# A change to a kernel

A Trainium2 kernel in raw Bass. Each change is traced through the code before it is run; then its result is given, and at the end why.

## The inputs

From the reference program:

~~~python
D_MODEL = 2048
BATCH = 1
SEQ = 256
DEPTH = 1
MEM_LEN = 256
MIX_W = D_MODEL
LRU_W = MIX_W // 4
LRU_BLOCKS = 4
LRU_CONV = 4
LRU_C = 8.0
ML_W = 3 * MIX_W // 8
ML_HEADS = 4
ML_DH = ML_W // ML_HEADS
ML_QKV_BLOCK = 4
ML_CONV = 4
ML_CHUNK = 128
MO_W = MIX_W - LRU_W - ML_W
MO_HEADS = 6
MO_DH = MO_W // MO_HEADS
MOBA_BLOCK = 256
MOBA_TOPK = 3
MOBA_Q_CHUNK = 16
XA_HEADS = 4
XA_DH = 128
XA_W = XA_HEADS * XA_DH
RMS_EPS = 1e-6
LN_EPS = 1e-5
NEG_INF = -1e30
SPLIT_SIZES = (LRU_W, LRU_W, ML_W, ML_W, ML_W, ML_HEADS, ML_HEADS, MO_W, MO_W, MO_W, MO_W)
IN_COLS = sum(SPLIT_SIZES)
SPLIT_POINTS = tuple(int(v) for v in np.cumsum(SPLIT_SIZES)[:-1])
DEPTH_2 = 2
GRID_W = 64
CTX_LEN = 256
N_MIXERS = 2
N_POOL_LAYERS = (DEPTH_2 + N_MIXERS - 1) // N_MIXERS
N_MLA_LAYERS = DEPTH_2 // N_MIXERS
POOL_WIDTH = D_MODEL
POOL_GROUPS = 4
POOL_GROUP_DIM = POOL_WIDTH // POOL_GROUPS
POOL_WINDOWS = (2, 4, 8, 16)
MLA_HEADS = 16
Q_LORA_RANK = 512
KV_LORA_RANK = 512
Q_BLOCK = 128
def setup_inputs(seed=0):
    out = dict(first_inputs(seed))
    for name, value in second_inputs(seed + 1).items():
        if name != "x":
            out[name + "_2"] = value
    return out
def setup_inputs(seed=0):
    import zlib
    import numpy as np
    out = dict(_drawn_inputs(seed))
    spreads = {}
    factors = {'mix_norm_g': 2.87,
     'lru_ba': 8.0,
     'lru_bx': 8.0,
     'ml_conv_b': 5.031,
     'ml_bi': 64.0,
     'ml_norm_g': 7.864,
     'xa_norm_g': 8.0,
     'mem_norm_g': 8.0,
     'ada_b_2': 3.274,
     'pool_b_grp_2': 8.0,
     'mla_q_norm_2': 3.429}
    for name, (base, spread) in spreads.items():
        noise = np.random.default_rng([zlib.crc32(name.encode()), seed]).standard_normal(out[name].shape)
        drawn = base * np.exp(spread * noise) if base else spread * noise
        out[name] = jnp.asarray(drawn.astype(out[name].dtype))
    for name, factor in factors.items():
        out[name] = (out[name] * factor).astype(out[name].dtype)
    return out
~~~

## The kernel

This version passes the check below. Parts that the changes do not touch are left out, as marked.

~~~python
from contextlib import ExitStack
import numpy as np
import concourse.bass as bass
from concourse import mybir
F32 = mybir.dt.float32
F32R = mybir.dt.float32r
ACT = mybir.ActivationFunctionType
ALU = mybir.AluOpType
AX = mybir.AxisListType
P = 128
T = 256
D = 2048
KD = D // P
GW = 512
KC = 4
# ... lines 16 to 19 left out
    def __init__(self, name, w, chunks, groups, tiles, seqs, kind, k_groups=1, stride=GW, width=None, pack=None,
                 half=0, src="xs", dest=None, col0=0, korder=None, banks=8):
        self.name, self.w = name, w
        self.chunks = chunks
        self.groups = groups
        self.tiles = tiles
        self.seqs = seqs
# ... lines 27 to 34 left out
        self.korder = korder or list(range(chunks))
# ... lines 36 to 45 left out
        p.chunk0, p.tile0 = chunk, tile
        p.freed = "act" if p.kind in ("copy1", "copy2", "grp", "gain1", "gain2") else "dve"
        p.free0 = count[p.freed]
        chunk += p.chunks * p.groups
        tile += (p.tiles - 1) * p.groups
        p.bank, p.bank_wait = {}, {}
# ... lines 52 to 87 left out
XAK, XAV = 32, 36
# ... lines 89 to 99 left out
    def inc(self, ins, *key):
        self.done += 1
        assert self.order[key] == self.done, (key, self.order[key], self.done)
        ins.then_inc(self.sem, 1)
        if self.chain:
            self.chain.wait_ge(self.sem, self.done)
    def wait(self, eng, *key):
        eng.wait_ge(self.sem, self.order[key])
def build(nc, a, out):
# ... lines 109 to 112 left out
    kv = Product("kv", wkv, 4, 2, 4, 1, "copy1", half=1, dest=XAK, banks=5)
# ... lines 114 to 120 left out
    pu = [Product(f"pu{g}", pw_in, 4, 1, 4, 2, "copy2", dest=("pool_u", g), col0=g * GW, banks=6) for g in range(4)]
    pg = [Product(f"pg{g}", a["pool_w_grp_2"][0][g], 1, 1, 4, 2, "grp", src="ps", dest=("y", 4 * g), banks=6) for g in range(4)]
    pgate = [Product(f"pgate{g}", pw_in, 4, 1, 4, 2, "gate2", dest=("y", 4 * g), col0=D + g * GW, banks=6) for g in range(4)]
    po = Product("po", pw_out, 4, 4, 4, 2, "gain2", src="mixed", dest=("y", 0), korder=[3, 2, 1, 0], banks=6)
    ckv = Product("ckv", mw_in, 4, 1, 4, 2, "copy2", dest=("y", 4), col0=GW, banks=6)
    kr = Product("kr", mw_in, 4, 1, 1, 2, "copy2", dest=("kr", 0), col0=2 * GW, width=64, pack="twice", banks=6)
    cq = Product("cq", mw_in, 4, 1, 4, 1, "copy1", dest=[32, 34, 36, 38], banks=6)
# ... lines 128 to 131 left out
    KV_SETS = [[32, 34, 36, 38], [40, 67, 42, 69]]
    uq = [Product(f"uq{j}", mw_uq, 1, 1, 3, 1, "copy1", half=1, width=384, pack="heads", col0=384 * j, dest=Q_SETS[j % 2], banks=4)
          for j in range(8)]
    ukv = [Product(f"ukv{j}", mw_ukv, 1, 1, 4, 2, "copy2", src="ps", col0=GW * j, dest=KV_SETS[j % 2], banks=4) for j in range(8)]
    mo = Product("mo", mw_out, 4, 4, 2, 1, "token", width=GW, banks=4)
    pool_chain = [pu[3], pu[2], pg[3], pu[1], pg[2], pu[0], pg[1], pgate[3], pg[0], pgate[2], pgate[1], pgate[0], po]
    products = [kv, win_a, win_b, win_c, mixa, mixo, xq, xo] + pool_chain + [cq, mg01, ckv, kr, mg23]
    for j in range(8):
        products += [uq[j], ukv[j]]
# ... lines 141 to 153 stand in the diff
            n = SPARSE[p].get(key[1:], 0) if p in SPARSE else ada.get(p, 0)
            UNITS[key] = list(range(unit, unit + n))
            unit += n
        if p is cq:
            assert unit == 160
    assert unit == 4 * 48
    ctx = ExitStack()
    with ctx:
# ... lines 162 to 166 left out
        def steps(name, order):
            st = Steps(sem(name), order)
            all_steps.append((name, st))
            return st
        BIG = sb("big", [P, NB, T])
        XS_AT = nc.sbuf_base
        XS = sb("operand", [P, KD, 2, 2 * T], F32R)
        PS_AT = nc.sbuf_base
        PS = sb("operand_small", [P, KC, 2, 2 * T], F32R)
# ... lines 176 to 178 left out
        HI = sb("w_high", [P, 2, KC, GW], F32R)
        LO = sb("w_low", [P, 2, KC, GW], F32R)
# ... lines 181 to 193 left out
        MODS = sb("modulations", [P, 6, KD])
        SC = sb("silu_c", [P, 2, KD])
        ident = sb("ident", [P, P])
        ones = sb("ones", [P, P])
        RST = sb("rstd", [P, T])
        small = sb("small", [P, 64])
        EPS = small[:, 60:61]
        EPSLN = small[:, 61:62]
        EPSSQ = small[:, 62:63]
        PB = [ctx.enter_context(nc.psum_tensor(f"bank{i}", [P, 512], F32)) for i in range(8)]
        raw_ready = [[sem(f"raw_ready{n}{h}") for h in range(2)] for n in range(2)]
        hi_ready, lo_ready, chunk_done, tile_done = sem("hi_ready"), sem("lo_ready"), sem("chunk_done"), sem("tile_done")
        dve_freed, act_freed = sem("bank_freed_dve"), sem("bank_freed_act")
# ... lines 207 to 218 left out
        def spare(n):
            return XSF[:, n // 2, n % 2, T:2 * T]
# ... lines 221 to 223 left out
        def sp_chunk(sp, p, i, j):
            c = p.chunk0 + p.chunks * i + j
            slot = c % 2
            cols = slice(p.col0 + p.stride * i, p.col0 + p.stride * i + p.width)
            for h in range(2):
                if c >= 2:
                    sp.wait_ge(lo_ready, 2 * (c - 2) + h + 1)
                row = (p.korder[j] * KC + 2 * h) * P
                src = p.w[row:row + 2 * P, cols].rearrange("(k p) n -> p k n", p=P)
                sp.dma_start(RAW[:, slot, 2 * h:2 * h + 2, 0:p.width], src).then_inc(raw_ready[slot][h], 16)
        def links(u):
            return 4 * u if u <= 160 else 640 + 2 * (u - 160)
        def sp_unit(sp, u):
            part, us = u % 8, u % 2
# ... lines 238 to 256 left out
        def act_high(act, p, i, j):
            c = p.chunk0 + p.chunks * i + j
            slot = c % 2
            for h in range(2):
                act.wait_ge(raw_ready[slot][h], 16 * (c // 2 + 1))
                if c >= 2:
                    act.wait_ge(chunk_done, 2 * (c - 2) + h + 1)
                ks = slice(2 * h, 2 * h + 2)
                for view in packed(p):
                    ins = nc.scalar.activation(view(HI[:, slot, ks, :], False), view(RAW[:, slot, ks, :], True), ACT.Copy)
                ins.then_inc(hi_ready, 1)
        def dve_low(dve, p, i, j):
            c = p.chunk0 + p.chunks * i + j
            slot = c % 2
            for h in range(2):
                dve.wait_ge(hi_ready, 2 * c + h + 1)
                ks = slice(2 * h, 2 * h + 2)
                for view in packed(p):
                    ins = nc.vector.tensor_sub(view(LO[:, slot, ks, :], False), view(RAW[:, slot, ks, :], True),
                                               view(HI[:, slot, ks, :], False).bitcast(F32))
                ins.then_inc(lo_ready, 1)
        def wait_tile(eng, p, i, n):
            if n < p.tiles - 1:
                eng.wait_ge(tile_done, p.tile0 + n + 1 + (p.tiles - 1) * i)
            else:
                eng.wait_ge(chunk_done, 2 * (p.chunk0 + p.chunks + p.chunks * i))
        def dest_ap(p, i, n):
            if isinstance(p.dest, list):
                if p.seqs == 1:
                    return tile(p.dest[p.tiles * i + n])
                return BIG[:, p.dest[n]:p.dest[n] + 2, :].rearrange("p a t -> p (a t)")
            if isinstance(p.dest, tuple):
                where, t0 = p.dest
                if where == "pool_u":
                    return UPAD[:, n]
                if where == "kr":
                    return KRT[:, :]
                base = YT0 + 2 * (t0 + n)
                if isinstance(i, int):
                    base += 2 * p.tiles * i
                    return BIG[:, base:base + 2, :].rearrange("p a t -> p (a t)")
                return BIG[:, bass.ds(base + 2 * p.tiles * i, 2), :].rearrange("p a t -> p (a t)")
            base = p.dest + n
            if isinstance(i, int):
                return BIG[:, base + p.tiles * i, :]
            return BIG[:, bass.ds(base + p.tiles * i, 1), :].rearrange("p a t -> p (a t)")
        def act_evac(act, p, i, only=None):
            for n in range(p.tiles) if only is None else [only]:
                if p.kind == "copy1":
                    wait_tile(act, p, i, n)
                    nc.scalar.activation(dest_ap(p, i, n), PB[p.bank[i, n]][:, 0:T], ACT.Copy).then_inc(act_freed, 1)
                elif p.kind == "copy2":
                    wait_tile(act, p, i, n)
                    src = PB[p.bank[i, n]][:, :]
                    d = dest_ap(p, i, n)
                    if p.dest[0] == "pool_u":
                        if p.dest[1] < 3:
                            act.wait_ge(split_lo, splits[f"pp{p.dest[1] + 1}"] + n + 1)
                        src = src.rearrange("p (s t) -> p s t", s=2)
                        d = d[:, :, 8:8 + T]
                    nc.scalar.activation(d, src, ACT.Copy).then_inc(act_freed, 1)
                elif p.kind == "grp":
                    wait_tile(act, p, i, n)
                    k = p.dest[1] + n
                    if p is pg[0]:
                        act.wait_ge(resid, pgate[3].steps0 + n + 1)
                    nc.scalar.activation(dest_ap(p, i, n), PB[p.bank[i, n]][:, :], ACT.Identity,
                                         bias=PBS[:, k:k + 1], scale=V["pool_s"][:, k:k + 1]).then_inc(act_freed, 1)
                elif p.kind == "gain2":
                    wait_tile(act, p, i, n)
                    k, d, bank = 4 * i + n, dest_ap(p, i, n), PB[p.bank[i, n]]
                    if k == 0:
                        act.wait_ge(md, GATES0)
                    for q in range(2):
                        nc.scalar.activation(d[:, q * T:(q + 1) * T], bank[:, q * T:(q + 1) * T], ACT.Copy,
                                             scale=MODS[:, 4 + q, k:k + 1])
                    if k >= 3:
                        po_dve.wait(act, "s", k - 2)
                    nc.scalar.activation(ACC2 if k == 0 else SQ2[k % 2], bank[:, :], ACT.Square).then_inc(act_freed, 1)
                elif p.kind == "gate1":
                    wait_tile(act, p, i, n)
                    nc.scalar.activation(dest_ap(p, i, n), PB[p.bank[i, n]][:, 0:T], ACT.Sigmoid).then_inc(gate_ready, 1)
                elif p.kind == "gate2":
                    wait_tile(act, p, i, n)
                    if p is pgate[2]:
                        act.wait_ge(split_lo, splits["pp0"] + 4)
                    elif p is not pgate[3]:
                        act.wait_ge(resid, p.steps0 - 4 + n + 1)
                    nc.scalar.activation(GT(p, n), PB[p.bank[i, n]][:, :], ACT.Sigmoid).then_inc(gate_ready, 1)
        def dve_evac(dve, p, i, only=None):
            for n in range(p.tiles) if only is None else [only]:
                d = dest_ap(p, i, n)
                if p.kind == "sum1":
                    wait_tile(dve, p, i, n)
                    both = PB[p.bank[i, n]][:, :].rearrange("p (s t) -> p t s", s=2)
                    nc.vector.tensor_reduce(d, both, AX.X, ALU.add).then_inc(dve_freed, 1)
# ... lines 353 to 355 left out
                elif p.kind == "add1":
                    wait_tile(dve, p, i, n | 1 if p.banks == 2 else n)
                    nc.vector.tensor_tensor(d, own_half(p, PB[p.bank[i, n]], n), d, ALU.add).then_inc(dve_freed, 1)
# ... lines 359 to 361 left out
                elif p.kind == "gate2":
                    dve.wait_ge(gate_ready, p.gate0 + n + 1)
                    nc.vector.tensor_tensor(GT(p, n), GT(p, n), PB[p.bank[i, n]][:, :], ALU.mult).then_inc(dve_freed, 1)
                    dve.wait_ge(dve_freed, p.free0 + n + 1)
                    nc.vector.tensor_tensor(d, GT(p, n), d, ALU.mult).then_inc(resid, 1)
        def dve_unit(dve, u):
            part, us = u % 8, u % 2
# ... lines 369 to 372 left out
            for k in range(2):
                for v in range(sides):
                    if part == 0 and k == 0:
                        ins = nc.vector.tensor_scalar(ACC[:, v], ARAW[:, us, k], SC[:, v, 0:1], None, ALU.mult)
                    else:
                        dve.wait_ge(ada_link, links(u) + sides * k + v + 1 - sides)
                        ins = nc.vector.scalar_tensor_tensor(ACC[:, v], ARAW[:, us, k],
                                                             SC[:, v, 2 * part + k:2 * part + k + 1], ACC[:, v],
                                                             ALU.mult, ALU.add)
# ... lines 382 to 385 left out
        def pe_ada(pe, b):
            pe.wait_ge(ada_link, links(8 * (b + 1)))
            if b in (8, 13):
                pe.wait_ge(rows_moved, 1 if b == 8 else 2)
            layer, m = divmod(b, 12)
            if b >= 20:
                ins = pe.matmul(PB[3][:, :], ones[:, :], ACC[:, 0, :], start=True, stop=True)
            else:
                for v in range(2):
                    r = 24 * layer + 12 * v + m
# ... lines 396 to 403 stand in the diff
            act.wait_ge(ada_summed, slabs)
            nc.scalar.activation(ROWS[turn], PB[4][0:48, :], ACT.Copy).then_inc(rows_moved, 1)
        halves = lambda ap: ap.rearrange("p (s t) -> p s t", s=2)
        GATE = [XSF[:, 4 + q, :, T:2 * T] for q in range(4)]
        GATE_BIAS = [XSF[:, 8 + q, :, T:2 * T] for q in range(4)]
        GATE_GAIN = [XSF[:, 12 + q, :, T:2 * T] for q in range(4)]
        gate_dve = steps("gate_rows_dve", [(x, q) for q in range(4) for x in ("b", "g")])
        def pool_gate_rows(pool):
            pool.wait_ge(chunk_done, 2 * (mg23.chunk0 + mg23.chunks * mg23.groups))
            for q in range(4):
                bias = a["ada_b_2"][1:2, 2 * D + GW * q:2 * D + GW * (q + 1)]
                gain = a["post_norm_2"][1:2, GW * q:GW * (q + 1)]
                pool.dma_start(GATE_BIAS[q], halves(bias).to_broadcast([P, 2, T])).then_inc(gate_rows_in, 16)
# ... lines 417 to 431 left out
        def pe_block(pe, p, i, j, n, k):
            slot = (p.chunk0 + p.chunks * i + j) % 2
            bank = PB[p.bank[i, n]]
            kk = p.korder[j] * KC + k
            hi, lo = HI[:, slot, k, n * P:(n + 1) * P], LO[:, slot, k, n * P:(n + 1) * P]
            first, last = j == 0 and k == 0, j == p.chunks - 1 and k == KC - 1
            if p.seqs == 1:
                x, out_ = (XS if p.src == "xs" else PS)[:, kk, :, p.half * T:(p.half + 1) * T], own_half(p, bank, n)
                first = first and not (p.banks == 2 and n % 2)
            elif p.src == "mixed":
                x, out_ = PS[:, kk - 12] if kk >= 12 else XS[:, kk], bank[:, :]
            else:
                x, out_ = (XS if p.src == "xs" else PS)[:, kk], bank[:, :]
# ... lines 445 to 450 left out
        def pe_bank(pe, p, i, n):
            if p.bank_wait[i, n]:
                pe.wait_ge(freed[p.bank_wait[i, n][0]], p.bank_wait[i, n][1])
        def pe_chunk(pe, p, i, j, slab=None):
            c = p.chunk0 + p.chunks * i + j
            for h in range(2):
                pe.wait_ge(lo_ready, 2 * c + h + 1)
                for n in range(p.tiles):
                    if j == 0 and h == 0:
                        pe_bank(pe, p, i, n)
                    for k in (2 * h, 2 * h + 1):
                        ins = pe_block(pe, p, i, j, n, k)
                    if n == p.tiles - 1:
                        ins.then_inc(chunk_done, 1)
                    elif h == 1 and j == p.chunks - 1:
                        ins.then_inc(tile_done, 1)
            if slab is not None:
                pe_ada(pe, slab)
        def pe_half(pe, p, j, seq, tiles, last):
            c = p.chunk0 + j
            for h in range(2):
                pe.wait_ge(lo_ready, 2 * c + h + 1)
                for n in tiles:
                    if seq and h == 0:
                        pe_bank(pe, p, 0, n)
                    for k in (2 * h, 2 * h + 1):
                        slot, kk = c % 2, p.korder[j] * KC + k
                        hi, lo = HI[:, slot, k, n * P:(n + 1) * P], LO[:, slot, k, n * P:(n + 1) * P]
                        x, out_ = XS[:, kk, :, seq * T:(seq + 1) * T], PB[p.bank[0, n]][:, seq * T:(seq + 1) * T]
# ... lines 480 to 482 left out
                if last and n == p.tiles - 1:
                    ins.then_inc(chunk_done, 1)
        def pe_tile(pe, p, n):
            if n == 0:
                pe.wait_ge(lo_ready, 2 * p.chunk0 + 1)
            pe_bank(pe, p, 0, n)
            for k in range(KC):
                if n == 0 and k == 2:
                    pe.wait_ge(lo_ready, 2 * p.chunk0 + 2)
                ins = pe_block(pe, p, 0, 0, n, k)
            if n == p.tiles - 1:
                ins.then_inc(chunk_done, 2)
            else:
                ins.then_inc(tile_done, 1)
# ... lines 497 to 505 left out
        def slab_after(p, i, j):
            done = [u // 8 for u in UNITS[p.name, i, j] if u % 8 == 7]
            return done[0] if done else None
# ... lines 509 to 544 left out
        def pe_product(pe, p, ready=None):
# ... lines 546 to 555 left out
        def sp_turn(sp, q, src):
            for part in range(4):
                cols = slice(512 * part, 512 * (part + 1))
                sp.dma_start(tok(q)[:, :, cols], src[:, cols].rearrange("(a p) f -> p a f", p=P)).then_inc(tok_in[q][part], 16)
        def pe_turn(pe, q, kk):
            n, banks = 8 * q + kk, TURNED_BANK[q]
            pe.wait_ge(tok_in[q][kk // 2], 16)
# ... lines 563 to 568 left out
        def act_turn(act, q, kk):
            banks = TURNED_BANK[q]
            act.wait_ge(tr_done, 8 * q + kk + 1)
            d = BIG[:, XDEST[q] + 2 * kk:XDEST[q] + 2 * kk + 2, :].rearrange("p k t -> p (k t)")
            nc.scalar.activation(d, PB[banks[kk % len(banks)]][:, :], ACT.Copy).then_inc(tr_free, 1)
# ... lines 574 to 580 left out
        def act_norm_high(act, n, first=0, last=None):
            for k in range(first, n["nk"] if last is None else last):
                act.wait_ge(hf_ready, n["hf0"] + k + 1)
                if n["shift"] is None:
                    nc.scalar.activation(n["dst"](k, 0), hf_tile(n, k), ACT.Copy).then_inc(xh_ready, 1)
                else:
                    nc.scalar.activation(n["dst"](k, 0), hf_tile(n, k), ACT.Identity, bias=n["shift"](k)).then_inc(xh_ready, 1)
        def dve_operand(dve, n, first, last):
            def low(k):
                dve.wait_ge(xh_ready, n["xh0"] + k + 1)
                hf, hi, lo = hf_tile(n, k), n["dst"](k, 0).bitcast(F32), n["dst"](k, 1)
                if n["shift"] is None:
                    nc.vector.tensor_sub(lo, hf, hi).then_inc(xs_ready, 1)
                else:
                    nc.vector.scalar_tensor_tensor(lo, hf, n["shift"](k), hi, ALU.add, ALU.subtract).then_inc(xs_ready, 1)
            for k in range(first, last):
                if k >= 4:
                    dve.wait_ge(xs_ready, n["xs0"] + k - 3)
                nc.vector.scalar_tensor_tensor(hf_tile(n, k), src_tiles(n, k), n["gain"](k), n["rst"],
                                               ALU.mult, ALU.mult).then_inc(hf_ready, 1)
                if k > first:
                    low(k - 1)
            low(last - 1)
# ... lines 604 to 620 left out
        RX, RY, RXC, RKV, RQ = tile(68), BIG[:, 76:78, :].rearrange("p a t -> p (a t)"), tile(76), \
# ... lines 622 to 627 left out
        def load_vectors(eng, part):
            setup.wait(eng, "rows")
            for name, src, n in VEC[0:12] if part == 0 else VEC[12:24]:
                b, r = place[name] // P, place[name] % P
                eng.dma_start(VROW[r:r + n, b * P:(b + 1) * P], src).then_inc(vec_in[part], 16)
# ... lines 633 to 653 left out
        def pe_front(pe):
# ... lines 655 to 668 left out
            setup.wait(pe, "ones")
# ... lines 670 to 686 left out
        def act_front(act):
# ... lines 688 to 691 left out
            s(small[:, 63:64], EPS, ACT.Sqrt).then_inc(root_table, 1)
            for kk in range(8):
                act_turn(act, 0, kk)
                if kk % 2:
# ... lines 696 to 698 left out
                    act.wait_ge(tr_free, kk + 1)
# ... lines 700 to 884 left out
        def act_lru_tap(act, b):
            lru_tap.inc(nc.scalar.activation(xc(b), tile(LX + b), ACT.Identity, bias=V["lru_conv_b"][:, b:b + 1],
                                             scale=V["lru_conv_w"][:, 12 + b:13 + b]), "c3", b)
# ... lines 888 to 970 left out
        def act_rates(act):
            s = nc.scalar.activation
            mg_dve.wait(act, "bm")
            mg_act.inc(s(rows(25).rearrange("p (c l) -> p c l", c=2), rB.rearrange("p (c l) -> p c l", c=2), ACT.Exp,
                         scale=-1.0), "em")
# ... lines 976 to 1064 left out
        def act_ml_tap(act, i):
            ml_tap.inc(nc.scalar.activation(UCT(i), tile(U + i), ACT.Identity, bias=V["ml_conv_b"][:, i:i + 1],
                                            scale=V["ml_conv_w"][:, 18 + i:19 + i]), "c3", i)
# ... lines 1068 to 1091 left out
        def pe_project(pe, i):
# ... lines 1093 to 1100 left out
            st.inc(pe.matmul(PB[6][:, T:T + P], UCT(i)[:, 0:P], BD(3 * i + 1), start=True, stop=True,
                             skip_group_check=True), "k", i)
# ... lines 1103 to 1129 left out
        def pe_states(pe, h):
# ... lines 1131 to 1134 left out
            for n, (t, r0, r1, off) in enumerate(segs(h)):
                w = WK(h)[:, off:off + r1 - r0]
                pe.matmul(bank[r0:r1, 256 * n:256 * n + DH], w, VTV[:, 0, DH * h:DH * (h + 1)], start=True, stop=True,
                          skip_group_check=True)
                ins = pe.matmul(bank[r0:r1, 256 * n + DH:256 * n + 193], w, ones[:, 0:1], start=True, stop=True,
                                skip_group_check=True)
# ... lines 1141 to 1551 left out
                st.inc(v.tensor_reduce(m[:, 0:2], src, AX.X, ALU.max), "mx", h)
# ... lines 1553 to 1691 left out
                st.inc(v.tensor_reduce(mb_stat(h)[:, 0:2], ML(h), AX.X, ALU.max), "mx", h)
# ... lines 1693 to 1725 left out
        def dve_mods(dve, l, turn):
# ... lines 1727 to 1729 left out
            for w in range(2):
                v.tensor_tensor(four_cols(MODS[:, 2 + w, :]), turned(turn)[:, w, 0:4, :], four_cols(V[f"ada_b{l}"][:, 0:16]), ALU.add).then_inc(md, 1)
                v.tensor_tensor(four_cols(MODS[:, w, :]), turned(turn)[:, w, 4:8, :], four_cols(V[f"ada_b{l}"][:, 16:32]), ALU.add).then_inc(md, 1)
                mdc[0] += 2
                dve.wait_ge(md, mdc[0])
                v.scalar_tensor_tensor(MODS[:, w, :], MODS[:, w, :], 1.0, V[f"pre{l}"], ALU.add, ALU.mult).then_inc(md, 1)
                mdc[0] += 1
        GFS = MODS[:, 4, :]
        def dve_final_gains(dve):
            v = nc.vector
            dve.wait_ge(md, mdc[0])
            v.tensor_tensor(MODS[:, 0, :], MODS[:, 0, :], V["final_g"], ALU.mult).then_inc(md, 1)
            v.tensor_tensor(GFS, V["final_g"], V["final_g"], ALU.mult).then_inc(md, 1)
            mdc[0] += 2
        def dve_gates(dve, l, turn):
# ... lines 1745 to 1747 left out
            for w in range(2):
                v.tensor_tensor(four_cols(MODS[:, 4 + w, :]), turned(turn)[:, w, 8:12, :], four_cols(V[f"ada_b{l}"][:, 32:48]), ALU.add).then_inc(md, 1)
                mdc[0] += 1
                dve.wait_ge(md, mdc[0])
                v.tensor_tensor(MODS[:, 4 + w, :], MODS[:, 4 + w, :], V[f"post{l}"], ALU.mult).then_inc(md, 1)
# ... lines 1753 to 1795 left out
        def act_mixo(act):
            s = nc.scalar.activation
            def operand(i):
                for n in range(4):
                    k = 4 * i + n
                    act.wait_ge(dve_freed, mixo.free0 + k + 1)
# ... lines 1802 to 1822 left out
            for j in range(4):
# ... lines 1824 to 1829 left out
                if j == 2:
                    act.wait_ge(chunk_done, 2 * (mixo.chunk0 + 8))
# ... lines 1832 to 1838 left out
        def dve_mixo(dve):
# ... lines 1840 to 1871 left out
            ctx_dve.wait(dve, "rx")
# ... lines 1873 to 1893 left out
        def act_xo(act):
            def squares(i):
                for n in range(4):
                    k = 4 * i + n
                    act.wait_ge(dve_freed, xo.free0 + k + 1)
# ... lines 1899 to 1901 left out
            nc.scalar.activation(small[:, 63:64], EPS, ACT.Sqrt).then_inc(root_table, 1)
# ... lines 1903 to 1934 left out
        PBS = small[:, 0:16]
# ... lines 1936 to 1947 left out
        def dve_pool(dve, g, n):
            v, st = nc.vector, pool_dve
            w, left = 2 ** (g + 1), 2 ** g
            dve.wait_ge(act_freed, pu[g].free0 + n + 1)
# ... lines 1952 to 1977 left out
        def act_pooled(act, g, n):
            pool_dve.wait(act, "p", g, n)
            if g < 3:
                act.wait_ge(chunk_done, 2 * (pg[g + 1].chunk0 + 1))
# ... lines 1982 to 1988 left out
        def act_gated(act, q):
            last = pg[0] if q == 3 else pgate[0]
            act.wait_ge(chunk_done, 2 * (last.chunk0 + last.chunks))
# ... lines 1992 to 1997 left out
        def act_pools(act):
            former = None
            for p in pool_chain[:-1]:
                for j in range(p.chunks):
# ... lines 2002 to 2022 left out
                    if p is pgate[2] and j == 2:
                        act_rows(act, 1, 13)
# ... lines 2025 to 2027 left out
            for i in range(po.groups):
                for j in range(po.chunks):
                    act_high(act, po, i, j)
                    if i == 0 and j == 0:
                        act_gated(act, 2)
                        act_evac(act, former, 0)
                    elif i == 0 and j == 1:
                        act_gated(act, 1)
                    elif i == 0 and j == 2:
                        act_gated(act, 0)
# ... lines 2038 to 2045 stand in the diff
                for j in range(p.chunks):
                    if p is not pu[3] or j:
                        dve_low(dve, p, 0, j)
                    if p is pu[3] and j:
                        dve_operand(dve, norms["pre0"], 4 * j, 4 * j + 4)
                    if p is pu[2] and j == 0:
                        dve_pool_setup(dve)
                    if p is pu[2] and j < 3:
# ... lines 2054 to 2056 left out
                        xo_dve.inc(nc.vector.tensor_tensor(quarter(32, 0), quarter(32, 0), quarter(32, j + 1), ALU.add),
                                   "x", j + 1)
                    if p is pu[1] and j == 0:
# ... lines 2060 to 2092 left out
            for i in range(po.groups):
                for j in range(po.chunks):
                    if (i, j) != (0, 1):
                        dve_low(dve, po, i, j)
                    if i == 0 and j == 0:
                        dve_gated(dve, 2)
                        dve_low(dve, po, 0, 1)
                        dve_evac(dve, former, 0)
                    elif i == 0 and j == 1:
                        dve_gated(dve, 1)
                    elif i == 0 and j == 2:
                        dve_gated(dve, 0)
                    dve_ada(dve, po, i, j)
                    k = 4 * i + j
                    xo_dve.wait(dve, "r1")
                    xo_dve.inc(nc.vector.scalar_tensor_tensor(tile(k), tile(k), V["final_g"][:, k:k + 1], RST[:, :],
                                                              ALU.mult, ALU.mult), "x1", k)
# ... lines 2110 to 2118 stand in the diff
                if p in pg:
                    ready = lambda e, j, g=pg.index(p): e.wait_ge(split_lo, splits[f"pp{g}"] + 4)
                if p is po:
                    ready = lambda e, j: e.wait_ge(split_lo, splits[f"py{po.korder[j]}"] + 4)
                if p is pu[3]:
                    ready = lambda e, j: e.wait_ge(xs_ready, norms["pre0"]["xs0"] + 4 * j + 4)
                if p is pgate[2]:
                    ready = lambda e, j: pe_rows(e, 1) if j == 3 else None
                if p is pu[3]:
# ... lines 2128 to 2133 stand in the diff
                    xo_dve.wait(pe, "x", 3)
# ... lines 2135 to 2143 stand in the diff
            dve.wait_ge(act_freed, po.free0 + k + 1)
            po_dve.inc(nc.vector.tensor_tensor(ACC2, ACC2, SQ2[k % 2], ALU.add), "s", k)
        yq = lambda s, q: BIG[:, YT0 + 8 * q + s:YT0 + 8 * q + s + 7:2, :]
# ... lines 2147 to 2171 stand in the diff
            act_high(act, cq, 0, 3)
            for i in range(2):
                for j in range(4):
                    act_high(act, mg01, i, j)
# ... lines 2176 to 2181 stand in the diff
                        post_dve.wait(act, "c", j)
                        if j == 3:
                            post_dve.wait(act, "ca", 1)
                        post_act.inc(s(SQC[j], quarter(CT0, j), ACT.Square), "c", j)
                    if i == 1 and j == 1:
                        post_pe.wait(act, "c")
                        post_act.inc(s(RXC, PB[5][:, 0:T], ACT.Sqrt, bias=EPS, scale=1.0 / D), "rc")
                    if i == 1 and j >= 1:
                        act_norm_high(act, n1c, 4 * j - 4, 4 * j)
            for j in range(4):
                act_high(act, ckv, 0, j)
                if j == 0:
                    act_norm_high(act, n1c, 12, 16)
                    act_evac(act, mg01, 1)
# ... lines 2196 to 2202 left out
            for i in range(2):
                for j in range(4):
                    act_high(act, mg23, i, j)
                    if i == 0 and j == 0:
                        act_evac(act, kr, 0)
                        post_act.inc(s(BIG[:, 64:68, :], src_tiles(norms["ckv"], 0, 4), ACT.Square), "kv0")
                        post_act.inc(s(BIG[:, 68:72, :], src_tiles(norms["ckvc"], 0, 4), ACT.Square), "kv1")
                    if i == 0 and j == 1:
                        post_act.inc(s(BIG[:, 16:20, :], src_tiles(norms["cq"], 0, 4), ACT.Square), "cq")
                    if i == 1 and j == 0:
                        act_evac(act, mg23, 0)
                        post_pe.wait(act, "kv")
                        post_act.inc(s(RKV, PB[5][:, :], ACT.Sqrt, bias=EPS, scale=1.0 / (4 * P)), "rkv")
                        post_pe.wait(act, "cq")
                        post_act.inc(s(RQ, PB[4][:, 0:T], ACT.Sqrt, bias=EPS, scale=1.0 / (4 * P)), "rq")
                    if i == 1 and j:
                        act_norm_high(act, norms[("ckv", "ckvc", "cq")[j - 1]])
            act_high(act, uq[0], 0, 0)
            act_evac(act, mg23, 1)
        def dve_latents(dve):
            v, st, n1, n1c = nc.vector, post_dve, norms["pre1"], norms["pre1c"]
# ... lines 2224 to 2245 stand in the diff
                            post_act.wait(dve, "c", j - 1)
                            st.inc(v.tensor_tensor(SQC[0], SQC[0], SQC[j - 1], ALU.add), "ca", j - 1)
                    elif j == 0:
                        post_act.wait(dve, "c", 3)
                        st.inc(v.tensor_tensor(SQC[0], SQC[0], SQC[3], ALU.add), "ca", 3)
                        dve_evac(dve, mg01, 0)
                    else:
                        if j == 1:
                            post_act.wait(dve, "rc")
                            st.inc(v.reciprocal(RXC, RXC), "rc")
                        dve_operand(dve, n1c, 4 * j - 4, 4 * j)
            for j in range(4):
                dve_low(dve, ckv, 0, j)
# ... lines 2259 to 2263 left out
            for i in range(2):
                for j in range(4):
                    dve_low(dve, mg23, i, j)
                    if i == 1 and j == 0:
                        dve_evac(dve, mg23, 0)
                        post_act.wait(dve, "rkv")
                        st.inc(v.reciprocal(RKV, RKV), "rkv")
                        post_act.wait(dve, "rq")
                        st.inc(v.reciprocal(RQ, RQ), "rq")
                    if i == 1 and j:
                        dve_operand(dve, norms[("ckv", "ckvc", "cq")[j - 1]], 0, 4)
            dve_low(dve, uq[0], 0, 0)
            dve.wait_ge(rope_in, 48)
            la_pe.wait(dve, "kr")
            dve_rope(dve, KRT[:, 0:T], ("kr1", "kr2", "kr3"), ())
            dve_evac(dve, mg23, 1)
        def pe_latents(pe):
            xs = lambda n, k: pe.wait_ge(xs_ready, norms[n]["xs0"] + k)
            def sums(bank, src, c0=0):
                for k in range(4):
# ... lines 2284 to 2301 stand in the diff
                    if i == 1 and j == 0:
                        post_dve.wait(pe, "ca", 3)
                        post_pe.inc(sums(5, 64), "c")
            for j in range(4):
                xs("pre1c", 4 * j + 4)
                pe_chunk(pe, ckv, 0, j)
            for j in range(4):
                pe_chunk(pe, kr, 0, j)
            for i in range(2):
                for j in range(4):
                    pe_chunk(pe, mg23, i, j)
                    if i == 0 and j == 1:
                        post_act.wait(pe, "kv1")
                        post_act.wait(pe, "rc")
                        sums(5, 64)
                        post_pe.inc(sums(5, 68, T), "kv")
                    if i == 0 and j == 2:
                        post_act.wait(pe, "cq")
                        post_pe.inc(sums(4, 16), "cq")
                    if i == 1 and j == 1:
                        post_act.wait(pe, "rkv")
                        pe.wait_ge(rope_in, 48)
                        pe.wait_ge(act_freed, kr.free0 + 1)
# ... lines 2325 to 2359 left out
        before = lambda j, u, n: divmod(4 * j + u - n, 4)
        def pe_pairs(pe):
# ... lines 2362 to 2391 left out
            for j in range(10):
# ... lines 2393 to 2405 left out
                if att:
                    pe.wait_ge(act_freed, uq[a].free0 + 3)
                    pe.wait_ge(act_freed, ukv[a].free0 + 4)
# ... lines 2409 to 2510 left out
        def dve_pairs(dve):
# ... lines 2512 to 2515 left out
                st.inc(v.tensor_reduce(m[:, 0:1], PB[5 + u % 2][:, :], AX.X, ALU.max), "mx", a, u)
# ... lines 2517 to 2528 left out
            for j in range(10):
                a = j - 1
                att, on = 0 <= a < 8, j < 8
                if j >= 2:
                    output(j - 2, 3)
                    la_act.wait(dve, "hi", j - 2)
# ... lines 2535 to 2608 left out
        def pe_tokens(pe, i, j):
            c = mo.chunk0 + 4 * i + j
            slot, end = c % 2, (i, j) == (3, 3)
            def part(h, n):
# ... lines 2613 to 2617 left out
                for k in (2 * h, 2 * h + 1):
# ... lines 2619 to 2621 left out
                    ins = pe.matmul(bank, x[:, 1, :], HI[:, slot, k, :], start=False, stop=j == 3 and k == 3,
                                    skip_group_check=True)
                return ins
            if end:
                for n in range(2):
                    for h in range(2):
                        pe.wait_ge(lo_ready, 2 * c + h + 1)
                        ins = part(h, n)
                    if n:
                        ins.then_inc(chunk_done, 2)
# ... lines 2632 to 2752 left out
def constants():
# ... lines 2754 to 2758 left out
    axis, part, f = (p % 64) // 32, (p % 32) // 16, p % 16
# ... lines 2760 to 2790 left out
~~~

## The check

Each version is built for the chip and then run in the instruction-level simulator with its race detector on. The run must end, and the outputs must be finite and agree with the reference within bounds. A version can fail by a data race, a semaphore race, a deadlock, NaN or inf, wrong values, a read of memory that it has not written, or a refusal by the build. The simulator fills memory that was never written with NaN and refuses most reads of bytes that still belong to an earlier tile.

## Change 1, to the kernel above

~~~diff
--- before.py
+++ after.py
@@ -141,13 +141,14 @@
     products += [mo]
     plan(products)
     ada = {win_a: 1, xo: 1, po: 2}
-    ada.update({p: 1 for p in pu})
+    ada.update({p: 2 if p is pu[0] else 1 for p in pu})
     ada.update({p: 2 for p in pg + pgate + uq + ukv})
     SPARSE = {kv: {(0, 2): 1, (0, 3): 1, (1, 0): 1, (1, 1): 1},
               win_c: {divmod(c, 4): n for c, n in ((3, 1), (7, 1), (8, 1), (9, 1), (10, 2), (11, 1), (12, 1), (15, 1),
                                                    (21, 2), (22, 2), (23, 1))},
               mixa: {(i, j): 2 if (i, j) in ((0, 0), (3, 1)) else 1 for i in range(4) for j in range(2)},
               mixo: {(i, j): 2 for i in range(4) for j in range(2)}}
+    SPARSE[po] = {(i, j): 2 for i in range(4) for j in range(4) if (i, j) < (3, 2)}
     UNITS, unit = {}, 0
     for p in products:
         for key in [(p.name, i, j) for i in range(p.groups) for j in range(p.chunks)]:
@@ -396,8 +397,8 @@
                     ins = pe.matmul(PB[4][0:48, :], PICK[:, 47 - r:95 - r], ACC[:, v, :], start=b == 0 and v == 0,
                                     stop=b == 19 and v == 1, skip_group_check=True)
             ins.then_inc(ada_summed, 1)
-        ROWS = [BIG[0:48, t:t + 2, :].rearrange("p a t -> p (a t)") for t in (40, 74, 69)]
-        TURN_BANK = {0: 6, 1: 5, 2: 7}
+        ROWS = [BIG[0:48, t:t + 2, :].rearrange("p a t -> p (a t)") for t in (40, 74, 68)]
+        TURN_BANK = {0: 6, 1: 5, 2: 4}
         def turned(turn):
             return PB[TURN_BANK[turn]][:, 0:192].rearrange("p (n l v m) -> p l v m n", n=4, l=2, v=2)[:, turn // 2]
         def act_rows(act, turn, slabs):
@@ -2038,8 +2039,6 @@
                     elif j == 0:
                         act_evac(act, po, i - 1)
             nc.scalar.activation(small[:, 63:64], EPS, ACT.Sqrt).then_inc(root_table, 1)
-            act_high(act, cq, 0, 0)
-            act_evac(act, po, po.groups - 1)
         def dve_pools(dve):
             former = None
             for p in pool_chain[:-1]:
@@ -2110,9 +2109,6 @@
                     if i and j == 0:
                         for k in range(4 * i - 4, 4 * i):
                             dve_po_sum(dve, k)
-            dve_low(dve, cq, 0, 0)
-            for k in range(12, 16):
-                dve_po_sum(dve, k)
         def pe_pools(pe):
             for p in pool_chain:
                 ready = None
@@ -2128,6 +2124,17 @@
                     for j in range(1, 4):
                         ready(pe, j)
                         pe_chunk(pe, p, 0, j, slab_after(p, 0, j))
+                elif p is po:
+                    for i in range(4):
+                        for j in range(4 if i < 3 else 0):
+                            if i == 0:
+                                ready(pe, j)
+                            pe_chunk(pe, p, i, j, slab_after(p, i, j))
+                    for j in range(2):
+                        for h in range(2):
+                            pe_po_half(pe, j, h, (0, 1))
+                        if slab_after(p, 3, j) is not None:
+                            pe_ada(pe, slab_after(p, 3, j))
                 else:
                     pe_product(pe, p, ready)
                 if p is pu[2]:
@@ -2135,9 +2142,58 @@
                     for k in range(4):
                         ins = pe.matmul(PB[5][:, 0:T], ones[:, :], BIG[:, 32 + k, :], start=k == 0, stop=k == 3)
                     xo_pe.inc(ins, "r1")
-        ACC2 = BIG[:, 66:68, :].rearrange("p a t -> p (a t)")
+        ACC2 = BIG[:, 70:72, :].rearrange("p a t -> p (a t)")
         SQ2 = [BIG[:, 72 + 2 * m:74 + 2 * m, :].rearrange("p a t -> p (a t)") for m in range(2)]
-        po_dve = steps("po_sums_dve", [("s", k) for k in range(1, 16)])
+        po_dve = steps("po_sums_dve", [("s", k) for k in range(1, 12)] + [(x, n) for x in ("sx", "sc") for n in range(4)])
+        po_pe = steps("po_latent_pe", [("x", n) for n in range(2)])
+        po_act = steps("po_latent_act", [("x", n) for n in range(4)])
+        SQLC = [spare(16 + n) for n in range(4)]
+        def po_region(seq, n):
+            return PB[po.bank[3, 2 * seq + n // 2]][:, T * (n % 2):T * (n % 2) + T]
+        def pe_po_half(pe, j, h, seqs):
+            c = po.chunk0 + 4 * 3 + j
+            pe.wait_ge(lo_ready, 2 * c + h + 1)
+            for n in range(4):
+                for k in (2 * h, 2 * h + 1):
+                    slot, kk = c % 2, po.korder[j] * KC + k
+                    hi, lo = HI[:, slot, k, n * P:(n + 1) * P], LO[:, slot, k, n * P:(n + 1) * P]
+                    x = PS[:, kk - 12] if kk >= 12 else XS[:, kk]
+                    for seq in seqs:
+                        first = (j, k) == (0, 0) and n % 2 == 0
+                        if first:
+                            pe_bank(pe, po, 3, 2 * seq + n // 2)
+                        for part in range(2):
+                            pe.matmul(po_region(seq, n), hi, x[:, part, seq * T:(seq + 1) * T], start=first and part == 0,
+                                      stop=False, skip_group_check=True)
+                    for seq in seqs:
+                        ins = pe.matmul(po_region(seq, n), lo, x[:, 0, seq * T:(seq + 1) * T], start=False,
+                                        stop=j == 3 and k == 3, skip_group_check=True)
+                if (j, h) == (3, 1) and seqs == (0,) and n % 2:
+                    po_pe.inc(ins, "x", n // 2)
+                if (j, h) == (3, 1) and seqs == (1,) and n < 3:
+                    ins.then_inc(tile_done, 1)
+            if seqs != (0,):
+                ins.then_inc(chunk_done, 1)
+        def act_po_latents(act):
+            po_dve.wait(act, "s", 11)
+            for n in range(4):
+                k, d = 12 + n, dest_ap(po, 3, n)
+                po_pe.wait(act, "x", n // 2)
+                nc.scalar.activation(d[:, 0:T], po_region(0, n), ACT.Copy, scale=MODS[:, 4, k:k + 1])
+                po_act.inc(nc.scalar.activation(tile(72 + n), po_region(0, n), ACT.Square), "x", n)
+        def act_po_context(act, n):
+            k, d = 12 + n, dest_ap(po, 3, n)
+            wait_tile(act, po, 3, n | 1)
+            nc.scalar.activation(d[:, T:2 * T], po_region(1, n), ACT.Copy, scale=MODS[:, 5, k:k + 1])
+            nc.scalar.activation(SQLC[n], po_region(1, n), ACT.Square).then_inc(act_freed, 1)
+        def dve_po_latent_sums(dve):
+            for n in range(4):
+                po_act.wait(dve, "x", n)
+                po_dve.inc(nc.vector.tensor_tensor(ACC2[:, 0:T], ACC2[:, 0:T], tile(72 + n), ALU.add), "sx", n)
+        def dve_po_context_sums(dve):
+            for n in range(4):
+                dve.wait_ge(act_freed, po.free0 + 12 + n + 1)
+                po_dve.inc(nc.vector.tensor_tensor(ACC2[:, T:2 * T], ACC2[:, T:2 * T], SQLC[n], ALU.add), "sc", n)
         def dve_po_sum(dve, k):
             if k == 0:
                 return
@@ -2147,25 +2203,34 @@
         four = lambda r: r.unsqueeze(1).to_broadcast([P, 4, T])
         SQX = [BIG[:, 64:68, :], BIG[:, 72:76, :]]
         SQC = [BIG[:, 64:68, :], BIG[:, 72:76, :], BIG[:, 68:72, :], BIG[:, 72:76, :]]
-        post_pe = steps("post_pe", [("ry",)] + [("x", q) for q in range(4)] + [("c",), ("kv",), ("cq",)])
-        post_act = steps("post_act", [("ry",)] + [("x", q) for q in range(4)] + [("rx",)] + [("c", q) for q in range(4)]
+        post_pe = steps("post_pe", [("ry",)] + [("x", q) for q in range(4)] + [("ryc",), ("c",), ("kv",), ("cq",)])
+        post_act = steps("post_act", [("ry",)] + [("x", q) for q in range(4)] + [("rx",), ("ryc",)] + [("c", q) for q in range(4)]
                          + [("rc",), ("kv0",), ("kv1",), ("cq",), ("rkv",), ("rq",)])
-        post_dve = steps("post_dve", [("ry",)] + [(n, q) for q in range(4) for n in ("mx", "x")] + [("ryc",), ("rx",)]
+        post_dve = steps("post_dve", [("ry",)] + [(n, q) for q in range(4) for n in ("mx", "x")] + [("rx",), ("ryc",)]
                          + [("mc", 0), ("c", 0), ("mc", 1), ("c", 1), ("mc", 2), ("c", 2), ("ca", 1), ("mc", 3), ("c", 3),
                             ("ca", 2), ("ca", 3), ("rc",), ("rkv",), ("rq",)])
+        LATENT_BANK = 5
         def act_latents(act):
             s, n1, n1c = nc.scalar.activation, norms["pre1"], norms["pre1c"]
+            act_rows(act, 2, 20)
+            act_po_latents(act)
             post_pe.wait(act, "ry")
-            post_act.inc(s(RY, PB[5][:, :], ACT.Sqrt, bias=EPS, scale=1.0 / D), "ry")
-            act_rows(act, 2, 20)
-            act_high(act, cq, 0, 1)
+            post_act.inc(s(RY[:, 0:T], PB[5][:, 0:T], ACT.Sqrt, bias=EPS, scale=1.0 / D), "ry")
+            act_high(act, cq, 0, 0)
             for q in range(4):
                 post_dve.wait(act, "x", q)
                 if q >= 2:
                     post_pe.wait(act, "x", q - 2)
                 post_act.inc(s(SQX[q % 2], quarter(0, q), ACT.Square), "x", q)
+                if q == 1:
+                    act_po_context(act, 0)
+                    act_po_context(act, 1)
+                if q == 2:
+                    act_high(act, cq, 0, 1)
             post_pe.wait(act, "x", 3)
-            post_act.inc(s(RX, PB[6][:, 0:T], ACT.Sqrt, bias=EPS, scale=1.0 / D), "rx")
+            post_act.inc(s(RX, PB[LATENT_BANK][:, 0:T], ACT.Sqrt, bias=EPS, scale=1.0 / D), "rx")
+            act_po_context(act, 2)
+            act_po_context(act, 3)
             act_norm_high(act, n1, 0, 12)
             act_high(act, cq, 0, 2)
             act_norm_high(act, n1, 12, 16)
@@ -2176,6 +2241,8 @@
                     if j == 0:
                         if i == 0:
                             act_evac(act, cq, 0)
+                            post_pe.wait(act, "ryc")
+                            post_act.inc(s(RY[:, T:2 * T], PB[5][:, T:2 * T], ACT.Sqrt, bias=EPS, scale=1.0 / D), "ryc")
                         else:
                             act_evac(act, mg01, 0)
                     if i == 0:
@@ -2224,22 +2291,28 @@
             def update(name, s, q, x, r):
                 st.inc(v.tensor_tensor(yq(s, q), yq(s, q), four(r), ALU.mult), "m" + name, q)
                 st.inc(v.tensor_tensor(x, x, yq(s, q), ALU.add), name, q)
+            dve_po_latent_sums(dve)
             post_act.wait(dve, "ry")
             st.inc(v.reciprocal(RY[:, 0:T], RY[:, 0:T]), "ry")
             for q in range(4):
                 update("x", 0, q, quarter(0, q), RY[:, 0:T])
+            dve_low(dve, cq, 0, 0)
             dve_mods(dve, 1, 2)
-            st.inc(v.reciprocal(RY[:, T:2 * T], RY[:, T:2 * T]), "ryc")
-            dve_low(dve, cq, 0, 1)
             post_act.wait(dve, "rx")
             st.inc(v.reciprocal(RX, RX), "rx")
-            dve_operand(dve, n1, 0, 12)
+            dve_operand(dve, n1, 0, 4)
+            dve_low(dve, cq, 0, 1)
+            dve_operand(dve, n1, 4, 12)
             dve_low(dve, cq, 0, 2)
             dve_operand(dve, n1, 12, 16)
+            dve_po_context_sums(dve)
             dve_low(dve, cq, 0, 3)
             for i in range(2):
                 for j in range(4):
                     dve_low(dve, mg01, i, j)
+                    if (i, j) == (0, 0):
+                        post_act.wait(dve, "ryc")
+                        st.inc(v.reciprocal(RY[:, T:2 * T], RY[:, T:2 * T]), "ryc")
                     if i == 0:
                         update("c", 1, j, quarter(CT0, j), RY[:, T:2 * T])
                         if j >= 2:
@@ -2284,18 +2357,27 @@
                     ins = pe.matmul(PB[bank][:, c0:c0 + T], ones[:, :], BIG[:, src + k, :], start=k == 0, stop=k == 3,
                                     skip_group_check=True)
                 return ins
-            po_dve.wait(pe, "s", 15)
-            post_pe.inc(pe.matmul(PB[5][:, :], ones[:, :], ACC2, start=True, stop=True), "ry")
+            for j in (2, 3):
+                for h in range(2):
+                    pe_po_half(pe, j, h, (0,))
+            pe_po_half(pe, 2, 0, (1,))
+            po_dve.wait(pe, "sx", 3)
+            post_pe.inc(pe.matmul(PB[5][:, 0:T], ones[:, :], ACC2[:, 0:T], start=True, stop=True, skip_group_check=True), "ry")
             pe_rows(pe, 2)
+            for j, h in ((2, 1), (3, 0), (3, 1)):
+                pe_po_half(pe, j, h, (1,))
             for q in range(4):
                 post_act.wait(pe, "x", q)
                 for k in range(4):
-                    ins = pe.matmul(PB[6][:, 0:T], ones[:, :], SQX[q % 2][:, k, :], start=q == 0 and k == 0,
+                    ins = pe.matmul(PB[LATENT_BANK][:, 0:T], ones[:, :], SQX[q % 2][:, k, :], start=q == 0 and k == 0,
                                     stop=q == 3 and k == 3)
                 post_pe.inc(ins, "x", q)
             for j in range(4):
                 xs("pre1", 4 * j + 4)
                 pe_chunk(pe, cq, 0, j)
+            po_dve.wait(pe, "sc", 3)
+            post_pe.inc(pe.matmul(PB[5][:, T:2 * T], ones[:, :], ACC2[:, T:2 * T], start=True, stop=True,
+                                  skip_group_check=True), "ryc")
             for i in range(2):
                 for j in range(4):
                     pe_chunk(pe, mg01, i, j)
~~~

### Trace

1. Hunks in order.
- `ada`, `SPARSE[po]`: pu[0] goes to 2 units per chunk, po drops its last two chunks; `UNITS` and slab positions move.
- `ROWS[2]` 69→68, `TURN_BANK[2]` 7→4.
- `act_pools`, `dve_pools`: cq chunk 0, po group 3's evacuation and its sums are removed.
- `pe_pools`: po gets its own loop; group 3 chunks 0 and 1 go through `pe_po_half`.
- `ACC2` moves to 70:72; new step semaphores `po_pe`, `po_act`; `SQLC` in XS columns T:2T; new helpers.
- `post_*` orders: "ryc" moves in `post_dve` and is new in `post_pe` and `post_act`. `act_latents`, `dve_latents`, `pe_latents` are reordered; latent sums go to bank 5.

2. Unit count. po had 16 × 2 = 32 units; now (i, j) < (3, 2) gives 14 × 2 = 28. pu[0] goes from 4 to 8. The sum is unchanged, so `assert unit == 160` at cq still holds. Counting back from 160: po 132, pgate0 124, pgate1 116, pgate2 108, pg0 106, pgate3 98, pg1 96, pu0 88. Slabs end at units 95 (pu0 j=3), 103 (pgate3 j=2), 111 (pgate2 j=1), 119, 127, 135, 143, 151 and 159. Unit 159 belongs to po (3,1).

3. Does slab 13 now deadlock? `pe_ada(13)` follows pgate2 j=1 and waits `rows_moved` 2. That comes from `act_rows(act, 1, 13)` at pgate2 j == 2, needing `ada_summed` 13, that is slabs 0 to 12; slab 12 ended in pgate3. From PE, the `act_high` of j=2 needs only chunk j=0's `chunk_done`, which precedes `pe_ada(13)` on PE. DVE's unit 112 at j=2 comes after its low, as the po loop shows that layout. The order of ACT work just before `act_rows` is left out, but nothing printed makes it wait on DVE after unit 112. Bank 4 is read by `act_rows` before slab 13 adds to it, as the wait enforces.

4. Slab 19: after `pe_po_half(pe, 1, h, (0, 1))`, `slab_after(p, 3, 1)` is 19, so `ada_summed` reaches 20, which `act_rows(act, 2, 20)` waits for. It then copies PB[4]. Transposing rows back into bank 4 must follow that copy; the operand of the transpose is that very copy. The wait itself in `pe_rows` is left out. DVE's read in `dve_mods` precedes the later `sums(4, 16)` through the post_dve and post_act chain.

5. Accumulation bits in group 3. Region (seq, n) is half n % 2 of bank[3, 2*seq + n//2]. For j=0, k=0, even n, the first matmul has start=True and clears the whole 2 KiB bank. Odd n never starts; its columns have clear bits, so its first write overwrites, as the Trainium skill's PSUM page states. No start occurs in that bank after the odd half is written, since `first` needs (j, k) == (0, 0) and even n, and n=0 finishes k=0 before n=1. The k=1 pass for n=0 has start False. Correct for both banks of both seqs. Stop falls on j=3, k=3 for the lo product.

6. Counts on PE. Group 3's `tile_done`: three increments at (3,1) with seqs (1,), n = 0..2, giving tile0+10..12, as three per group requires. `wait_tile(act, po, 3, 1)` asks tile0+11; n=2 and 3 ask `chunk_done` 2*(chunk0+16). Halves j=0,1 increment once each with (0,1); j=2,3 only in the (1,) passes, so each half counts once and in order. HI slots thus stay held until both seqs have read them.

7. Bank reuse by cq: six banks rotating would give cq tiles 0..3 the banks of po tiles 10, 11, 12 and 13; the plan code is left out. Would `act_freed` still mean what the plan assumes? Counts free0+13..16 come from `act_po_context` 0..3, after all latent reads on the FIFO ACT queue. Bank [3,0] and [3,1] are read by then; [3,2] is read by contexts 0 and 1 before count 15, [3,3] by 2 and 3 before 16. Every assumed count is late enough.

8. Same-bank collisions: latents of n=0,1 wait `po_pe` x 0, set on n=1's last matmul, while PE works on [3,1]. Contexts 0,1 read [3,2] after n=1, while PE writes [3,3]. No bank is shared.

9. Bank 5. "ry" goes to columns 0:T; the x sums restart it after `post_act` x 0, and RY's read is earlier on ACT. ryc in T:2T follows cq, whose operand needs RX, so RX's read has finished. "c" waits "ca" 3, after the ryc reciprocal. Ordered.

10. SBUF overlaps. ROWS[2] 68:70 against RX at 68: RX is written after `post_pe` x 3, later on PE than `pe_rows`. ACC2 70:72 against SQC[2] 68:72: written after post_dve "c" 2, beyond "ryc". tile(72+n) follows `po_dve` s 11, which ends all SQ2 reads; SQX[1] 72:76 follows post_dve "x" 1, after the "sx" sums. The first occupant of tiles 68 and 71 before po is not printed, but `ACC2` is first written after all po operand splits.

11. SQLC is XS rows 8 and 9, columns T:2T, which po reads at j=1 (`korder[1]` = 2, kk 8..11). Contexts start after (3,1) of the (1,) pass, so those reads are over. Does pre1's operand overwrite context data still being read? pre1 feeds cq with half 0, columns 0:T; pending passes use seq 1, columns T:2T. Seq 0 reads end before "ry". The location of `hf_tile` is left out. pre1c's overwrite of SQLC comes after "sc".

12. Deadlock walk. ACT: rows, latents, RY, cq high 0. That high needs `chunk_done` of (3,2): h0 before "ry" on PE, h1 after `pe_rows`; neither waits on it. DVE: sx, ry, four updates, then low of cq 0, so x q is ready for ACT. ACT contexts 0,1 after x 1 need (3,1), issued on PE before waiting x 0. High of cq 1 needs (3,3), also issued. DVE waits rx after that; operand 0..4, low cq 1, already high. "sc" needs act_freed 16, given before `act_norm_high`. PE's ryc waits sc 3, done before DVE's low of cq 3. ACT's ryc precedes "c" 0; DVE's ryc follows its low of mg01 (0,0), whose high ACT issued first. No cycle.

13. Step orders. post_dve: ry, mx/x pairs, rx, ryc, mc 0; post_act: x, rx, ryc, c; post_pe: x, ryc, c; po_dve: s 1..11, sx, sc. All match the code order, so the `inc` asserts hold.

14. Values: latent gains use MODS 4, context MODS 5; `dve_mods` writes rows 0 to 3 only. The yq(0,3) writes precede sx, the yq(1,3) writes precede sc. Both Square outputs are fp32 in SBUF, legal for ACT.

15. Weighing: no fault appears. The riskiest new access is the pre1 operand write into XS while context passes still read it; `x[:, part, seq * T:(seq + 1) * T]` with seq 1 keeps the bytes apart. The residual doubt is hidden placement: `hf_tile`, tiles 68 and 71, and the ACT order around pgate2. The forecast is a pass.

Verdict before the run: it passes the check (chance of passing: 80 in 100).

### Result

The version passed the check. It also gave the right result on a Trainium2 chip.

## Why change 1 passed

A near version failed with a data race:

~~~text
PsumBankConflict: PSUM bank conflict (core 0): Activation READ(bank6) and the earlier PE WRITE(bank6) both use PSUM bank 6, partitions 0-31, and nothing orders them: the earlier instruction is PE instruction #6556 and engine Activation is only synchronized with PE instructions through #6537.
Prior Instruction I-16619 :  PE Matmult wait:S[lo_ready]>=269 out=[dt.float32@bank6_set+256:[[512, 128], [1, 256]]] in=[dt.float32r@operand_set+4352:[[16384, 128], [1, 256]], dt.float32r@w_high_set:[[4096, 128], [1, 128]]] start_tensor_calc=False stop_tensor_calc=False tile_size=(128, 128) tile_position=(0, 0) 
[cut]
~~~

From that version to this one (the hunks that bear on the fault; one other is left out):

~~~diff
--- before.py
+++ after.py
@@ -2127,8 +2127,13 @@
                 elif p is po:
                     for i in range(4):
-                        for j in range(4 if i < 3 else 2):
+                        for j in range(4 if i < 3 else 0):
                             if i == 0:
                                 ready(pe, j)
                             pe_chunk(pe, p, i, j, slab_after(p, i, j))
+                    for j in range(2):
+                        for h in range(2):
+                            pe_po_half(pe, j, h, (0, 1))
+                        if slab_after(p, 3, j) is not None:
+                            pe_ada(pe, slab_after(p, 3, j))
                 else:
                     pe_product(pe, p, ready)
@@ -2141,8 +2146,10 @@
         SQ2 = [BIG[:, 72 + 2 * m:74 + 2 * m, :].rearrange("p a t -> p (a t)") for m in range(2)]
         po_dve = steps("po_sums_dve", [("s", k) for k in range(1, 12)] + [(x, n) for x in ("sx", "sc") for n in range(4)])
-        po_pe = steps("po_latent_pe", [("x", n) for n in range(4)])
+        po_pe = steps("po_latent_pe", [("x", n) for n in range(2)])
         po_act = steps("po_latent_act", [("x", n) for n in range(4)])
         SQLC = [spare(16 + n) for n in range(4)]
-        def pe_po_half(pe, j, h, seq):
+        def po_region(seq, n):
+            return PB[po.bank[3, 2 * seq + n // 2]][:, T * (n % 2):T * (n % 2) + T]
+        def pe_po_half(pe, j, h, seqs):
             c = po.chunk0 + 4 * 3 + j
             pe.wait_ge(lo_ready, 2 * c + h + 1)
@@ -2151,26 +2158,33 @@
                     slot, kk = c % 2, po.korder[j] * KC + k
                     hi, lo = HI[:, slot, k, n * P:(n + 1) * P], LO[:, slot, k, n * P:(n + 1) * P]
-                    x, out_ = XS[:, kk, :, seq * T:(seq + 1) * T], PB[po.bank[3, n]][:, seq * T:(seq + 1) * T]
-                    pe.matmul(out_, hi, x[:, 0, :], start=False, stop=False, skip_group_check=True)
-                    pe.matmul(out_, hi, x[:, 1, :], start=False, stop=False, skip_group_check=True)
-                    ins = pe.matmul(out_, lo, x[:, 0, :], start=False, stop=j == 3 and k == 3, skip_group_check=True)
-                if (j, h, seq) == (3, 1, 0):
-                    po_pe.inc(ins, "x", n)
-                if (j, h, seq) == (3, 1, 1) and n < 3:
+                    x = PS[:, kk - 12] if kk >= 12 else XS[:, kk]
+                    for seq in seqs:
+                        first = (j, k) == (0, 0) and n % 2 == 0
+                        if first:
+                            pe_bank(pe, po, 3, 2 * seq + n // 2)
+                        for part in range(2):
+                            pe.matmul(po_region(seq, n), hi, x[:, part, seq * T:(seq + 1) * T], start=first and part == 0,
+                                      stop=False, skip_group_check=True)
+                    for seq in seqs:
+                        ins = pe.matmul(po_region(seq, n), lo, x[:, 0, seq * T:(seq + 1) * T], start=False,
+                                        stop=j == 3 and k == 3, skip_group_check=True)
+                if (j, h) == (3, 1) and seqs == (0,) and n % 2:
+                    po_pe.inc(ins, "x", n // 2)
+                if (j, h) == (3, 1) and seqs == (1,) and n < 3:
                     ins.then_inc(tile_done, 1)
-            if seq:
+            if seqs != (0,):
                 ins.then_inc(chunk_done, 1)
         def act_po_latents(act):
             po_dve.wait(act, "s", 11)
             for n in range(4):
-                k, d, bank = 12 + n, dest_ap(po, 3, n), PB[po.bank[3, n]]
-                po_pe.wait(act, "x", n)
-                nc.scalar.activation(d[:, 0:T], bank[:, 0:T], ACT.Copy, scale=MODS[:, 4, k:k + 1])
-                po_act.inc(nc.scalar.activation(tile(72 + n), bank[:, 0:T], ACT.Square), "x", n)
+                k, d = 12 + n, dest_ap(po, 3, n)
+                po_pe.wait(act, "x", n // 2)
+                nc.scalar.activation(d[:, 0:T], po_region(0, n), ACT.Copy, scale=MODS[:, 4, k:k + 1])
+                po_act.inc(nc.scalar.activation(tile(72 + n), po_region(0, n), ACT.Square), "x", n)
         def act_po_context(act, n):
-            k, d, bank = 12 + n, dest_ap(po, 3, n), PB[po.bank[3, n]]
-            wait_tile(act, po, 3, n)
-            nc.scalar.activation(d[:, T:2 * T], bank[:, T:2 * T], ACT.Copy, scale=MODS[:, 5, k:k + 1])
-            nc.scalar.activation(SQLC[n], bank[:, T:2 * T], ACT.Square).then_inc(act_freed, 1)
+            k, d = 12 + n, dest_ap(po, 3, n)
+            wait_tile(act, po, 3, n | 1)
+            nc.scalar.activation(d[:, T:2 * T], po_region(1, n), ACT.Copy, scale=MODS[:, 5, k:k + 1])
+            nc.scalar.activation(SQLC[n], po_region(1, n), ACT.Square).then_inc(act_freed, 1)
         def dve_po_latent_sums(dve):
             for n in range(4):
@@ -2346,11 +2360,11 @@
             for j in (2, 3):
                 for h in range(2):
-                    pe_po_half(pe, j, h, 0)
-            pe_po_half(pe, 2, 0, 1)
+                    pe_po_half(pe, j, h, (0,))
+            pe_po_half(pe, 2, 0, (1,))
             po_dve.wait(pe, "sx", 3)
             post_pe.inc(pe.matmul(PB[5][:, 0:T], ones[:, :], ACC2[:, 0:T], start=True, stop=True, skip_group_check=True), "ry")
             pe_rows(pe, 2)
             for j, h in ((2, 1), (3, 0), (3, 1)):
-                pe_po_half(pe, j, h, 1)
+                pe_po_half(pe, j, h, (1,))
             for q in range(4):
                 post_act.wait(pe, "x", q)
~~~

The deciding rule is the message's, and the PSUM skill page agrees: two engines may not touch one PSUM bank in one partition quadrant unordered, even at disjoint columns.

The risk lies where ACT reads finished latent sums while PE still accumulates context sums. The near version kept both sequences of a tile in one bank: `PB[po.bank[3, n]][:, seq * T:(seq + 1) * T]`. PE signalled the latent half of tile 0, computed tiles 1 to 3, then began `pe_po_half(pe, 2, 0, 1)`, whose wait is on `lo_ready` and not on ACT's read of that bank.

The message fits this. Operand offset 4352 is 4·1024 + 256: kk 4, high part, sequence 1, so j is 2 and k is 0. Tiles 1 to 3 issue 18 matmuls after #6537, so #6556 is the next one: tile 0's first context matmul, writing columns from 256 of bank 6. The ACT read is likely the tile 0 read in `act_po_latents`, released by `po_pe` x 0.

Now `po.bank[3, 2 * seq + n // 2]` gives latents the group's first two banks and context the last two. Within a latent pair, the increment under `n % 2` with `po_pe.wait(act, "x", n // 2)` holds ACT until the odd tile is finished. On the context side, `wait_tile(act, po, 3, n | 1)` does the same.

The trace in hindsight. Step 8 decided it: the paired waits and "No bank is shared". It spelled out pair against pair within each sequence, but not the crossing that failed in the near version: ACT on latents against PE's context pass. Steps 5 and 7 supply the bank map that closes it. Step 15 ranked the pre1 operand write into XS as riskiest, though the bank split was.

Steps 11 and 15 are false on one point: no context pass is still pending when pre1's operand is written. `dve_operand(dve, n1, 0, 4)` follows `post_act.wait(dve, "rx")`, which needs `post_pe` x 3, and PE issues those sums after its last `pe_po_half`. The write is therefore ordered behind every po read of XS, and the disjoint columns are not what protects it. The conclusion of no fault there stands.

Recounted: po starts at unit 132, unit 159 falls in (3, 1), and `tile_done` is tile0+10 to 12. Steps 3, 4, 7, 10 and 11 leaned on left-out lines: ACT's order before `act_rows`, the wait in `pe_rows`, the plan, earlier users of tiles 68 and 71, and `hf_tile`. The pass shows no fault from these in the run.

To carry over. When a change lets one engine drain part of a PSUM accumulation while TensorE continues on the rest, check that the two parts lie in different banks, since disjoint columns of one bank do not separate them. Check too that the signal to the reader comes after the last write to everything sharing its bank, or that TensorE waits for the read before it writes to that bank again.
